# A change to a kernel

A Trainium2 kernel in raw Bass. Each change is traced through the code before it is run; then its result is given, and at the end why.

## The inputs

From the reference program:

~~~python
D_MODEL = 1024
BATCH = 1
SEQ = 256
DEPTH = 2
CHUNK = 64
HEAD_DIM = 64
ATT_HEADS = 8
ATT_KV_HEADS = 2
ATT_GROUP = ATT_HEADS // ATT_KV_HEADS
WINDOW = 128
WIN_CHUNKS = WINDOW // CHUNK
RET_HEADS = 4
RET_QK_DIM = 64
RET_V_DIM = 128
D_ATT = ATT_HEADS * HEAD_DIM
D_KV = ATT_KV_HEADS * HEAD_DIM
D_RQK = RET_HEADS * RET_QK_DIM
D_RET = RET_HEADS * RET_V_DIM
D_MIX = D_ATT + D_RET
D_IN = D_ATT + 2 * D_KV + 2 * D_RQK + 2 * D_RET
SPLIT_POINTS = [D_ATT, D_ATT + D_KV, D_ATT + 2 * D_KV, D_ATT + 2 * D_KV + D_RQK,
                D_ATT + 2 * D_KV + 2 * D_RQK, D_ATT + 2 * D_KV + 2 * D_RQK + D_RET]
N_BUCKETS = 32
MAX_DISTANCE = 128
D_FF = 2816
N_EXPERTS = 8
TOP_K = 2
N_DENSE = (DEPTH + 1) // 2
N_MOE = DEPTH // 2
EPS = 1e-6
NEG = -1e30
kernel_name = "hybrid_swa_sink_retention_moe_block"
f32 = jnp.float32
_drawn_inputs = setup_inputs
def setup_inputs(seed: int = 0) -> dict:
    key = jax.random.key(seed)
    ks = jax.random.split(key, 16)
    nrm = lambda k, shape, scale: jax.random.normal(k, shape, f32) * scale
    return {
        "x": nrm(ks[0], (BATCH, SEQ, D_MODEL), 1.0),
        "ln_mix": 1.0 + nrm(ks[1], (DEPTH, D_MODEL), 0.02),
        "w_in": nrm(ks[2], (DEPTH, D_MODEL, D_IN), D_MODEL ** -0.5),
        "w_out": nrm(ks[3], (DEPTH, D_MIX, D_MODEL), D_MIX ** -0.5),
        "rel_bias_table": nrm(ks[4], (N_BUCKETS, ATT_HEADS), 0.5),
        "sinks": nrm(ks[5], (DEPTH, ATT_HEADS), 1.0),
        "ln_ffn": 1.0 + nrm(ks[6], (DEPTH, D_MODEL), 0.02),
        "ffn_w_gate": nrm(ks[7], (N_DENSE, D_MODEL, D_FF), D_MODEL ** -0.5),
        "ffn_w_up": nrm(ks[8], (N_DENSE, D_MODEL, D_FF), D_MODEL ** -0.5),
        "ffn_w_down": nrm(ks[9], (N_DENSE, D_FF, D_MODEL), D_FF ** -0.5),
        "router_w": nrm(ks[10], (N_MOE, D_MODEL, N_EXPERTS), D_MODEL ** -0.5),
        "exp_w_gate": nrm(ks[11], (N_MOE, N_EXPERTS, D_MODEL, D_FF), D_MODEL ** -0.5),
        "exp_w_up": nrm(ks[12], (N_MOE, N_EXPERTS, D_MODEL, D_FF), D_MODEL ** -0.5),
        "exp_w_down": nrm(ks[13], (N_MOE, N_EXPERTS, D_FF, D_MODEL), D_FF ** -0.5),
        "ln_final": 1.0 + nrm(ks[14], (D_MODEL,), 0.02),
    }
def setup_inputs(seed=0):
    import zlib
    import numpy as np
    out = dict(_drawn_inputs(seed))
    spreads = {}
    factors = {'sinks': 3.158, 'ln_final': 2.878}
    for name, (base, spread) in spreads.items():
        noise = np.random.default_rng([zlib.crc32(name.encode()), seed]).standard_normal(out[name].shape)
        drawn = base * np.exp(spread * noise) if base else spread * noise
        out[name] = __import__('jax').numpy.asarray(drawn.astype(out[name].dtype))
    for name, factor in factors.items():
        out[name] = (out[name] * factor).astype(out[name].dtype)
    return out
~~~

## The kernel

This version passes the check below. Parts that the changes do not touch are left out, as marked.

~~~python
from contextlib import ExitStack
import numpy as np
import concourse.bass as bass
from concourse import mybir
F32 = mybir.dt.float32
F32R = mybir.dt.float32r
I32 = mybir.dt.int32
ALU = mybir.AluOpType
ACT = mybir.ActivationFunctionType
AX = mybir.AxisListType.X
P = 128
SEQ, D_MODEL, DEPTH = 256, 1024, 2
TT = SEQ // P
DK = D_MODEL // P
CHUNK, HEAD_DIM = 64, 64
NCH = SEQ // CHUNK
ATT_HEADS, KV_HEADS = 8, 2
PAIRS = ATT_HEADS // 2
RET_HEADS, RET_V = 4, 128
D_ATT = ATT_HEADS * HEAD_DIM
D_IN = 2304
COL_K, COL_V = 512, 640
COL_RQ, COL_RV, COL_RG = 768, 1280, 1792
N_BUCKETS, MAX_DISTANCE = 32, 128
D_FF = 2816
N_EXPERTS = 8
N_PAIRS = N_EXPERTS // 2
EPS = 1e-6
NEG = -1e30
REL = 192
UNIT = 2048
ALIGN = 128
PIECE = UNIT // 2
RING = 11
HIGHS, LOWS = 6, 3
IN_N = 256
IN_UNITS = D_IN // IN_N
OUT_UNITS = DK // 2
FC = 256
NJ = D_FF // FC
FT = D_FF // P
GU_UNITS = 2 * NJ
DOWN_UNITS = FT // 2
FFN_UNITS = GU_UNITS + DOWN_UNITS
FFN_PIECES = 2 * FFN_UNITS
GU_PIECES = 2 * GU_UNITS
MIX_UNITS = IN_UNITS + OUT_UNITS
MIX_PIECES = 2 * MIX_UNITS
FRONT_UNITS = 2 * MIX_UNITS + FFN_UNITS
FRONT_PIECES = 2 * FRONT_UNITS
IN_PIECES = 2 * IN_UNITS
E_CHUNKS = [(512 * c, 512) for c in range(5)] + [(2560, 256)]
NC = len(E_CHUNKS)
GATE_WHOLE = {7: (0, 1), 23: (2, 3), 35: (4,), 43: (5,)}
UP_WHOLE = {15: (0, 1), 31: (2, 3), 39: (4,), 43: (5,)}
TURNED = {17: 0, 18: 1, 33: 2, 34: 3, 41: 4, 45: 5}
PICK_TURN = 20
EARLY = 3
WARM_COPY, WARM_CHOICE, WARM_MARK = 2, 10, 5
START_BUSY, FIRST_BUSY = 8, 6
PROB_TURN, RET_TURN, ATT_OUT, RET_OUT, YR_TURN = 12, 13, 14, 17, 20
RET_SCORE = {15: (0, 1), 16: (2, 3)}
EXP_CHUNKS = {7: (0, 1), 8: (2, 3)}
SPREAD_BANKS = (4, 5, 6, 7)
C_ID, C_IOTA, C_TRI, C_ONE, C_DEC = 0, 128, 256, 384, 512
C_COS = C_DEC + RET_HEADS * 256
C_SIN = C_COS + TT * 64
C_RANK = C_SIN + TT * 64
C_ALL = C_RANK + TT * N_EXPERTS
CHOSEN = 1000.0
def constants():
    c = np.zeros((P, C_ALL), np.float32)
    n = np.arange(P)
    c[:, C_ID:C_ID + P] = np.eye(P)
    c[:, C_IOTA:C_IOTA + P] = CHOSEN + n[None, :]
    c[:, C_TRI:C_TRI + P] = n[:, None] < n[None, :]
    c[:, C_ONE:C_ONE + P] = 1.0
    diff = np.arange(256)[None, :] - n[:, None]
    for h in range(RET_HEADS):
        gamma = 1.0 - 2.0 ** (-5.0 - h)
        c[:, C_DEC + 256 * h:C_DEC + 256 * (h + 1)] = np.where(
            diff >= 0, np.exp(np.log(gamma) * np.maximum(diff, 0)), 0.0) / 8.0
    angle = (1.0 / (np.float32(10000.0) ** np.linspace(0, 1, 32, dtype=np.float32))).astype(np.float32)
    theta = (np.arange(SEQ, dtype=np.float32)[:, None] * np.repeat(angle, 2)[None, :]).astype(np.float32)
    sign = np.tile([-1.0, 1.0], 32)
    for t in range(TT):
        rows = theta[t * P:(t + 1) * P].astype(np.float64)
        c[:, C_COS + 64 * t:C_COS + 64 * (t + 1)] = np.cos(rows)
        c[:, C_SIN + 64 * t:C_SIN + 64 * (t + 1)] = np.sin(rows) * sign
        c[:, C_RANK + 8 * t:C_RANK + 8 * (t + 1)] = np.arange(8, 0, -1)
    return c
def bucket_rows():
    rel = np.arange(REL) - 127
    half = N_BUCKETS // 2
    exact = half // 2
    dist = np.abs(rel)
    ratio = np.log(np.maximum(dist, 1).astype(np.float32) / np.float32(exact)).astype(np.float32)
    large = exact + (ratio / np.float32(np.log(MAX_DISTANCE / exact)) * np.float32(half - exact)).astype(np.int32)
    bucket = np.where(rel > 0, half, 0) + np.where(dist < exact, dist, np.minimum(large, half - 1))
    return (np.arange(N_BUCKETS)[:, None] == bucket[None, :]).astype(np.float32)
class Chain:
    def __init__(self, eng, sem):
        self.eng, self.sem, self.n = eng, sem, 0
# ... lines 104 to 107 left out
    def also(self, ins):
        self.n += 1
        ins.then_inc(self.sem, 1)
def trunk(nc, x, ln_mix, w_in, w_out, rel_bias_table, sinks, ln_ffn, ffn_w_gate, ffn_w_up, ffn_w_down,
          router_w, exp_w_gate, exp_w_up, exp_w_down, ln_final, consts, buckets, out):
    with ExitStack() as ctx:
        def sb(name, shape, dt=F32):
            return ctx.enter_context(nc.sbuf_tensor(name, shape, dt))
        def sem(name):
            return ctx.enter_context(nc.semaphore(name))
        gain_col = sb("gain_col", [P, 4 * DK])
        cst = sb("cst", [P, C_ALL])
        bias = sb("bias", [P, PAIRS, 128])
        rstd = sb("rstd", [P, 3, 2])
# ... lines 122 to 134 left out
        esink = sb("esink", [P, 16])
        rden = sb("rden", [P, 16])
        posx = sb("posx", [P, TT, 16])
        gatex = sb("gatex", [P, TT, 16])
        rstd_e = sb("rstd_e", [P, 2])
        table_first = sb("table_first", [P, 1])
        passes_i = sb("passes_i", [P, 1], I32)
        rw_sb = sb("rw_sb", [P, DK, N_EXPERTS])
# ... lines 143 to 149 left out
        x_sb = sb("x_sb", [P, TT, D_MODEL])
# ... lines 151 to 154 left out
        def at(name, offset, shape, dt=F32):
            return nc.alloc_sbuf_tensor_at(name, shape, dt, offset=base_of + offset)
# ... lines 157 to 189 left out
        hid_e = at("hid_e", 30720, [P, 2, 512])
        pick = at("pick", 47104, [P, TT, 2 * P], F32R)
        xg_lo = at("xg_lo", 38912, [P, TT, D_MODEL], F32R)
        oe_hi = at("oe_hi", 30720, [P, D_MODEL], F32R)
        oe_lo = at("oe_lo", 34816, [P, D_MODEL], F32R)
        psum = ctx.enter_context(nc.psum_tensor("psum", [P, 8, 512], F32))
        def bank(b):
            return psum[:, b, :]
        def turned(n, k):
# ... lines 199 to 203 left out
        def proj_bank(layer, u, t):
            return 4 + (2 * u + t + 2 * layer) % 4
        def gate_chunk(c):
            b, col = (c % 2, 0) if c < 5 else (1, 0)
            return psum[:, b, col:col + E_CHUNKS[c][1]]
        def up_chunk(c):
            b, col = (2 + c % 2, 0) if c < 5 else (1, 256)
            return psum[:, b, col:col + E_CHUNKS[c][1]]
# ... lines 212 to 219 left out
        iota = cst[:, C_IOTA:C_IOTA + P]
        tri = cst[:, C_TRI:C_TRI + P]
        ones = cst[:, C_ONE:C_ONE + P]
        skew = nc.dram_tensor("skew", [ATT_HEADS, 64, REL], F32, kind="Internal").ap()
        first_landed = sem("first_landed")
        raw_landed = [sem(f"raw_landed{s}") for s in range(RING)]
        hi_made = sem("hi_made")
        lo_vec = sem("lo_vec")
        piece_used = sem("piece_used")
# ... lines 229 to 238 left out
        rstd_made = sem("rstd_made")
# ... lines 240 to 251 left out
        x_added = sem("x_added")
# ... lines 253 to 257 left out
        e_gate, e_hid = sem("e_gate"), sem("e_hid")
        e_turned, e_hi, e_lo = sem("e_turned"), sem("e_hi"), sem("e_lo")
        picked, gathered, g_hi, g_lo = sem("picked"), sem("gathered"), sem("g_hi"), sem("g_lo")
        pick_turned, put_ready = sem("pick_turned"), sem("put_ready")
        down_half = sem("down_half")
        oe_hi_made, oe_lo_made, spread = sem("oe_hi_made"), sem("oe_lo_made"), sem("spread")
        rstd_gathered, rstd_e_made = sem("rstd_gathered"), sem("rstd_e_made")
        out_made0, out_made1, out_written = sem("out_made0"), sem("out_made1"), sem("out_written")
        zeros_made = sem("zeros_made")
        vec_links, pool_links = sem("vec_links"), sem("pool_links")
        front = []
        for layer in range(DEPTH):
# ... lines 270 to 274 left out
        def landed_by(kind):
            return 32 if kind == "gu" else 16
        front_landed, front_total = [], [0] * RING
        for u, (kind, _, _) in enumerate(front):
# ... lines 279 to 287 left out
        def high_slot(p):
            return w_hi[:, (p - FRONT_PIECES) % HIGHS, :]
        def low_slot(p):
            return w_lo[:, (p - FRONT_PIECES) % LOWS, :]
        def raw_piece(slot, half):
            return raw[:, slot, half * PIECE:(half + 1) * PIECE]
# ... lines 294 to 311 left out
        def high_part_e(act, i, q):
            if q >= FFN_PIECES:
                return
            slot = e_slot[q // 2]
            if q % 2 == 0:
                act.wait_ge(raw_landed[slot], e_total[slot] * i + (front_total[slot] + e_landed[q // 2]))
            act.wait_ge(piece_used, FFN_PIECES * i + (FRONT_PIECES + q - HIGHS + 1))
            nc.scalar.activation(w_hi[:, q % HIGHS, :], raw_piece(slot, q % 2), ACT.Copy).then_inc(hi_made, 1)
        def low_part_e(eng, i, q):
            if q >= FFN_PIECES:
                return
            eng.wait_ge(hi_made, FFN_PIECES * i + (FRONT_PIECES + q + 1))
            eng.wait_ge(piece_used, FFN_PIECES * i + (FRONT_PIECES + q - LOWS + 1))
            eng.tensor_tensor(w_lo[:, q % LOWS, :], raw_piece(e_slot[q // 2], q % 2),
                              w_hi[:, q % HIGHS, :].bitcast(F32), ALU.subtract).then_inc(lo_vec, 1)
# ... lines 327 to 415 left out
        def _(pool):
            pool.dma_start(sink_all[:], sinks.rearrange("l h -> (l h)").partition_broadcast(P)).then_inc(sinks_landed, 16)
            def rope(layer, part):
                u = 3 + part
                pool.wait_ge(proj_act, IN_UNITS * layer + u + 1)
                pool.wait_ge(proj_vec, IN_UNITS * layer + u + 1)
                if part == 0:
                    pool.wait_ge(qk_turned, layer + 1)
                    pool.wait_ge(c_landed, 16)
                for t in range(TT):
                    src = proj[:, t, u * IN_N:(u + 1) * IN_N].rearrange("p (h d) -> p h d", d=64)
                    dst = proj[:, t, part * IN_N:(part + 1) * IN_N].rearrange("p (h d) -> p h d", d=64)
                    tmp = rope_tmp[:, t * IN_N:(t + 1) * IN_N].rearrange("p (h d) -> p h d", d=64)
                    cos = cst[:, C_COS + 64 * t:C_COS + 64 * (t + 1)].unsqueeze(1).to_broadcast([P, 4, 64])
                    sin = cst[:, C_SIN + 64 * t:C_SIN + 64 * (t + 1)].unsqueeze(1).to_broadcast([P, 4, 64])
                    pool.tensor_tensor(dst, src, cos, ALU.mult).then_inc(pool_links, 1)
                    pool.tensor_tensor(tmp[:, :, 0::2], src[:, :, 1::2], sin[:, :, 0::2], ALU.mult).then_inc(pool_links, 1)
                    pool.tensor_tensor(tmp[:, :, 1::2], src[:, :, 0::2], sin[:, :, 1::2], ALU.mult).then_inc(pool_links, 1)
                    done = TT * (2 * layer + part) + t + 1
                    pool.wait_ge(pool_links, 3 * done)
                    pool.tensor_tensor(dst, dst, tmp, ALU.add).then_inc(roped, 1)
                    pool.wait_ge(roped, done)
            first = 0
            for layer in range(DEPTH):
                for s in range(MIX_PIECES):
                    if layer == 0 and s == 3:
                        pool.dma_start(rw_sb[:], router_w[0].rearrange("(k p) e -> p k e", p=P)).then_inc(rw_landed, 16)
                    if s == 5:
                        pool.wait_ge(skew_written, 16)
                        pool.wait_ge(piece_used, first + 1)
                        pool.memset(score[:, 0, :, 0:64], NEG).then_inc(pad_ready, 1)
                    if s == 7:
                        rope(layer, 0)
                    if s == 9:
                        rope(layer, 1)
                    if layer == 1 and s == RET_OUT:
                        pool.wait_ge(att_done, 2)
                        pool.dma_start(gain[:], ln_ffn[1].partition_broadcast(P)).then_inc(gain_landed, 16)
                first += MIX_PIECES + FFN_PIECES
            pool.wait_ge(xg_made, TT)
            pool.dma_start(gain_last, ln_final.partition_broadcast(P)).then_inc(gain_landed, 16)
            pool.wait_ge(route_ready, 1)
            n = pool.value_load(passes_i[0:1, 0:1], min_val=1, max_val=2)
            pool.wait_ge(gain_landed, 32)
            pool.wait_ge(x_added, n * (4 * N_EXPERTS) + 11)
            pool.tensor_tensor(xg[:, 0, :], x_sb[:, 0, :], gain_last, ALU.mult).then_inc(xg_made, 1)
        @block.scalar
        def _(act):
# ... lines 464 to 612 left out
            def gather_high(v, b):
                act.wait_ge(gathered, 4 * v + (b + 1))
                nc.scalar.activation(aT_hi[:, 2 * b:2 * b + 2, :], bank(b).rearrange("p (k t) -> p k t", k=2), ACT.Copy).then_inc(g_hi, 1)
            act.wait_ge(route_ready, 1)
            n_pass = act.value_load(passes_i[0:1, 0:1], min_val=1, max_val=2)
            def output_high(o, last=False, o_pass=0):
                for b in range(2):
                    if last and b == 0:
                        act.wait_ge(down_half, o_pass + 1)
                    else:
                        act.wait_ge(piece_used, FFN_PIECES * o + (FRONT_PIECES + FFN_PIECES))
                    nc.scalar.activation(oe_hi[:, 512 * b:512 * (b + 1)], bank(6 + b), ACT.Copy).then_inc(oe_hi_made, 1)
            def act_expert(r, e):
                i, v, j = N_EXPERTS * r + e, N_PAIRS * r + e // 2, e % 2
                for q in range(EARLY if e == 0 else 0, HIGHS):
                    if e == 0 and q == EARLY:
                        for b in range(4):
                            gather_high(v, b)
                    if e > 0 and j == 0 and q in (2, 3):
                        gather_high(v, q)
                    if e > 0 and q == HIGHS - 1:
                        output_high(i - 1)
                    high_part_e(act, i, q)
                for q in range(FFN_PIECES):
                    for c in GATE_WHOLE.get(q, ()):
                        act.wait_ge(piece_used, FFN_PIECES * i + (FRONT_PIECES + q + 1))
                        if c == 0:
                            act.wait_ge(rstd_e_made, v + 1)
                        if c >= 2:
                            act.wait_ge(e_turned, NC * i + (c - 1))
                        nc.scalar.activation(hid_e[:, c % 2, 0:E_CHUNKS[c][1]], gate_chunk(c), ACT.Silu, scale=rstd_e[:, j:j + 1]).then_inc(e_gate, 1)
                    if q in TURNED:
                        c = TURNED[q]
                        act.wait_ge(e_turned, NC * i + (c + 1))
                        col, width = E_CHUNKS[c]
                        nc.scalar.activation(heT_hi[:, col // P:(col + width) // P, :],
                                             psum[:, 4 + c % 2, 0:width].rearrange("p (k t) -> p k t", t=P), ACT.Copy).then_inc(e_hi, 1)
                    if q == PICK_TURN:
                        act.wait_ge(pick_turned, i + 1)
                        nc.scalar.activation(put[:], psum[:, 6, 0:TT * P], ACT.Copy).then_inc(put_ready, 1)
                    if j == 1 and e < N_EXPERTS - 1 and q in (57, 59):
                        gather_high(v + 1, (q - 57) // 2)
                    high_part_e(act, i, q + HIGHS)
            with act.Fori(0, n_pass) as r:
                with act.If(r > 0):
                    for q in range(EARLY):
                        high_part_e(act, N_EXPERTS * r, q)
                with act.Else():
                    pass
                for e in range(N_EXPERTS):
                    act_expert(r, e)
                output_high(N_EXPERTS * r + N_EXPERTS - 1, True, r)
            nc.scalar.activation(table_first[:], rstd[:, 0, 0:1], ACT.Sqrt)
            for half in range(2):
                for t in range(TT):
                    cols = slice(512 * half, 512 * (half + 1))
                    act.wait_ge(x_added, n_pass * (4 * N_EXPERTS) + (9 + 2 * half + t))
                    nc.scalar.activation(squares[:, t, cols], x_sb[:, t, cols], ACT.Square,
                                         accum_out=ssum_end[:, half, t:t + 1]).then_inc(squared, 1)
            act.wait_ge(var_made, 5)
# ... lines 673 to 677 left out
        def _(dve):
# ... lines 679 to 860 left out
            def wide(c):
                return c.unsqueeze(2).to_broadcast([P, TT, N_EXPERTS])
# ... lines 863 to 882 left out
            def mark_slots(i):
                for t in range(TT):
                    for j in range(2):
                        slot = posx[:, t, i + j:i + j + 1] if isinstance(i, int) else posx[:, t, bass.ds(i + j, 1)]
                        dve.tensor_scalar(pick[:, t, j * P:(j + 1) * P], iota, slot, None, ALU.is_equal).then_inc(picked, 1)
            def gather_low(v, b):
                dve.wait_ge(g_hi, 4 * v + (b + 1))
                dve.tensor_tensor(aT_lo[:, 2 * b:2 * b + 2, :], bank(b).rearrange("p (k t) -> p k t", k=2),
                                  aT_hi[:, 2 * b:2 * b + 2, :].bitcast(F32), ALU.subtract).then_inc(g_lo, 1)
            def rstd_low(v):
                dve.wait_ge(rstd_gathered, v + 1)
                dve.tensor_copy(rstd_e[:], psum[:, 5, 300:302]).then_inc(rstd_e_made, 1)
            def output_low(o):
                for b in range(2):
                    dve.wait_ge(oe_hi_made, 2 * o + (b + 1))
                    cols = slice(512 * b, 512 * (b + 1))
                    dve.tensor_tensor(oe_lo[:, cols], bank(6 + b), oe_hi[:, cols].bitcast(F32), ALU.subtract).then_inc(oe_lo_made, 1)
            def add_output(o):
                dve.wait_ge(x_added, 4 * o + 12)
                for half in range(2):
                    for t in range(TT):
                        dve.wait_ge(spread, 4 * o + (2 * half + t + 1))
                        xs = x_sb[:, t, 512 * half:512 * (half + 1)]
                        dve.scalar_tensor_tensor(out=xs, in0=bank(SPREAD_BANKS[2 * t + half]), scalar=gatex[:, t, bass.ds(o, 1)], in1=xs,
                                                 op0=ALU.mult, op1=ALU.add).then_inc(x_added, 1)
            mark_slots(0)
            link(dve.tensor_scalar(passes_f[:], passes_f[:], float(P), 1.0, ALU.is_gt, ALU.add))
# ... lines 910 to 921 left out
            link(dve.tensor_tensor(part2, e2, part1, ALU.mult))
            link.also(dve.tensor_tensor(gates, hot1, wide(part1), ALU.mult))
            link(dve.tensor_tensor(tmp, hot2, wide(part2), ALU.mult))
            for r in range(2):
                link.also(dve.tensor_tensor(gatex[:, :, 8 * r:8 * r + 8], gates, tmp, ALU.add))
            dve.wait_ge(route_ready, 1)
            n_pass = dve.value_load(passes_i[0:1, 0:1], min_val=1, max_val=2)
            def vec_expert(r, e):
                i, v, j = N_EXPERTS * r + e, N_PAIRS * r + e // 2, e % 2
                for q in range(1 if e == 0 else 0, LOWS):
                    low_part_e(dve, i, q)
                if j == 0:
                    rstd_low(v)
                if e > 0:
                    output_low(i - 1)
                for q in range(FFN_PIECES):
                    if e > 0 and q == 3:
                        add_output(i - 1)
                    for c in UP_WHOLE.get(q, ()):
                        dve.wait_ge(piece_used, FFN_PIECES * i + (FRONT_PIECES + q + 1))
                        dve.wait_ge(e_gate, NC * i + (c + 1))
                        part = hid_e[:, c % 2, 0:E_CHUNKS[c][1]]
                        dve.scalar_tensor_tensor(out=part, in0=up_chunk(c), scalar=rstd_e[:, j:j + 1], in1=part,
                                                 op0=ALU.mult, op1=ALU.mult).then_inc(e_hid, 1)
                    if q in TURNED:
                        c = TURNED[q]
                        dve.wait_ge(e_hi, NC * i + (c + 1))
                        col, width = E_CHUNKS[c]
                        cols = slice(col // P, (col + width) // P)
                        dve.tensor_tensor(heT_lo[:, cols, :], psum[:, 4 + c % 2, 0:width].rearrange("p (k t) -> p k t", t=P),
                                          heT_hi[:, cols, :].bitcast(F32), ALU.subtract).then_inc(e_lo, 1)
                    if j == 1 and e < N_EXPERTS - 1 and q == 48:
                        dve.wait_ge(pick_turned, i + 1)
                        mark_slots(i + 1)
                    if j == 1 and e < N_EXPERTS - 1 and q in (58, 60):
                        gather_low(v + 1, (q - 58) // 2)
                    low_part_e(dve, i, q + LOWS)
                    if j == 0 and q < 2:
                        gather_low(v, 2 + q)
            with dve.Fori(0, n_pass) as r:
                with dve.If(r > 0):
                    dve.wait_ge(pick_turned, N_EXPERTS * r)
                    mark_slots(N_EXPERTS * r)
                    for b in range(2):
                        gather_low(N_PAIRS * r, b)
                    low_part_e(dve, N_EXPERTS * r, 0)
                with dve.Else():
                    pass
                for e in range(N_EXPERTS):
                    vec_expert(r, e)
                output_low(N_EXPERTS * r + N_EXPERTS - 1)
                add_output(N_EXPERTS * r + N_EXPERTS - 1)
            dve.wait_ge(x_added, n_pass * (4 * N_EXPERTS) + 12)
            dve.wait_ge(gain_landed, 32)
            dve.wait_ge(squared, 4 * TT + 4)
            link(dve.tensor_tensor(ssum[:], ssum_end[:, 0, :], ssum_end[:, 1, :], ALU.add))
# ... lines 978 to 986 left out
        def _(pe):
            def turn(dst, src):
                return pe.matmul(dst, src, ident, is_transpose=True, start=True, stop=True, skip_group_check=True)
            def mm(dst, a, b, start, stop):
                return pe.matmul(dst, a, b, start=start, stop=stop, skip_group_check=True)
# ... lines 992 to 1006 left out
            def piece(p, products, i=None, each=False, tiles=None):
                r = p if i is not None else p - FRONT_PIECES
                high, low = w_hi[:, r % HIGHS, :], w_lo[:, r % LOWS, :]
                if i is None:
                    pe.wait_ge(hi_made, p + 1)
                else:
                    pe.wait_ge(hi_made, FFN_PIECES * i + (FRONT_PIECES + p + 1))
                for n, (dst, hi, lo, cols, start, stop) in enumerate(products):
                    if tiles:
                        pe.wait_ge(h_hi, tiles[n])
                        pe.wait_ge(h_lo, tiles[n])
                    mm(dst, hi, high[:, cols], start, False)
                    mm(dst, lo, high[:, cols], False, False)
                if i is None:
                    pe.wait_ge(lo_vec, p + 1)
                else:
                    pe.wait_ge(lo_vec, FFN_PIECES * i + (FRONT_PIECES + p + 1))
                for n, (dst, hi, lo, cols, start, stop) in enumerate(products):
                    ins = mm(dst, hi, low[:, cols], False, stop)
                    if each and n < len(products) - 1:
                        ins.then_inc(product_out, 1)
                ins.then_inc(piece_used, 1)
# ... lines 1029 to 1225 left out
            def gather(count):
                pe.wait_ge(picked, count)
                for part, t in ((0, 0), (0, 1), (1, 0), (1, 1)):
                    if part == 1:
                        pe.wait_ge(xg_lo_made, t + 1)
                    for k in range(DK):
                        dst = psum[:, k // 2, (k % 2) * SEQ:(k % 2 + 1) * SEQ]
                        tokens = (xg_lo if part else xg_hi)[:, t, k * P:(k + 1) * P]
                        first_one, last_one = part == t == k % 2 == 0, part == t == k % 2 == 1
                        ins = mm(dst, tokens, pick[:, t, :], first_one, last_one)
                        if last_one:
                            ins.then_inc(gathered, 1)
                for j in range(2):
                    for t in range(TT):
                        ins = mm(psum[:, 5, 300 + j:301 + j], pick[:, t, j * P:(j + 1) * P].bitcast(F32), rstd[:, 2, t:t + 1], j == t == 0,
                                 j == t == 1)
                ins.then_inc(rstd_gathered, 1)
            def spread_out(o, v):
                pe.wait_ge(rstd_e_made, v + 1)
                for half in range(2):
                    for t in range(TT):
                        if t == 0:
                            pe.wait_ge(oe_hi_made, 2 * o + (half + 1))
                            pe.wait_ge(oe_lo_made, 2 * o + (half + 1))
                        cols = slice(512 * half, 512 * (half + 1))
                        b = SPREAD_BANKS[2 * t + half]
                        mm(bank(b), put[:, t * P:(t + 1) * P], oe_hi[:, cols], True, False)
                        mm(bank(b), put[:, t * P:(t + 1) * P], oe_lo[:, cols], False, True).then_inc(spread, 1)
            pe.wait_ge(rstd_made, 4)
            pe.wait_ge(xg_hi_made, TT)
            gather(4)
            pe.wait_ge(route_ready, 1)
# ... lines 1258 to 1275 left out
            def tensor_expert(r, e):
                i, v, j = N_EXPERTS * r + e, N_PAIRS * r + e // 2, e % 2
                mine = slice(j * P, (j + 1) * P)
                for q in range(FFN_PIECES):
# ... lines 1280 to 1292 left out
                        piece(q, prods, i=i)
                    else:
                        ft = q - GU_PIECES
                        if ft == 0:
                            pe.wait_ge(put_ready, i + 1)
                        if ft % 4 == 0:
                            pe.wait_ge(e_hi, NC * i + (ft // 4 + 1))
                            pe.wait_ge(e_lo, NC * i + (ft // 4 + 1))
                        prods = []
                        for half in range(2):
                            prods.append((bank(6 + half), heT_hi[:, ft, :], heT_lo[:, ft, :],
                                          slice(512 * half, 512 * (half + 1)), ft == 0, ft == FT - 1))
                        piece(q, prods, i=i)
                    if e > 0 and q == 3:
                        spread_out(i - 1, v)
                    if q in TURNED:
                        c = TURNED[q]
                        pe.wait_ge(e_hid, NC * i + (c + 1))
                        if c == 0:
                            pe.wait_ge(x_added, 4 * i + 12)
                        if c >= 2:
                            pe.wait_ge(e_hi, NC * i + (c - 1))
                            pe.wait_ge(e_lo, NC * i + (c - 1))
                        for k in range(E_CHUNKS[c][1] // P):
                            ins = turn(psum[:, 4 + c % 2, k * P:(k + 1) * P], hid_e[:, c % 2, k * P:(k + 1) * P])
                        ins.then_inc(e_turned, 1)
                    if q == PICK_TURN:
                        for t in range(TT):
                            ins = turn(psum[:, 6, t * P:(t + 1) * P], pick[:, t, mine].bitcast(F32))
                        ins.then_inc(pick_turned, 1)
# ... lines 1323 to 1325 left out
                        gather(4 * v + 8)
            with pe.Fori(0, n_pass) as r:
                with pe.If(r > 0):
                    pe.wait_ge(x_added, (4 * N_EXPERTS) * r + 12)
                    gather(4 * N_PAIRS * r + 4)
                with pe.Else():
                    pass
                for e in range(N_EXPERTS):
                    tensor_expert(r, e)
                spread_out(N_EXPERTS * r + N_EXPERTS - 1, N_PAIRS * r + N_PAIRS - 1)
_INS = ["x", "ln_mix", "w_in", "w_out", "rel_bias_table", "sinks", "ln_ffn", "ffn_w_gate", "ffn_w_up", "ffn_w_down",
        "router_w", "exp_w_gate", "exp_w_up", "exp_w_down", "ln_final"]
def kernel(**inputs):
    import concourse.bacc as bacc
    from concourse.bass_utils import run_bass_kernel_spmd
    nc = bacc.Bacc("TRN2", target_bir_lowering=False, num_devices=1)
    arrays = {f"in_{name}": np.ascontiguousarray(inputs[name]) for name in _INS}
    arrays["const_tables"] = constants()
    arrays["const_buckets"] = bucket_rows()
    args = [nc.dram_tensor(name, a.shape, mybir.dt.from_np(a.dtype), kind="ExternalInput").ap() for name, a in arrays.items()]
    out = nc.dram_tensor("out", (1, SEQ, D_MODEL), F32, kind="ExternalOutput").ap()
    trunk(nc, *args, out)
    r = run_bass_kernel_spmd(nc, [arrays], core_ids=[0])
    return r.results[0]["out"]
~~~

## The check

Each version is built for the chip and then run in the instruction-level simulator with its race detector on. The run must end, and the outputs must be finite and agree with the reference within bounds. A version can fail by a data race, a semaphore race, a deadlock, NaN or inf, wrong values, a read of memory that it has not written, or a refusal by the build. The simulator fills memory that was never written with NaN and refuses most reads of bytes that still belong to an earlier tile.

## Change 1, to the kernel above

~~~diff
--- before.py
+++ after.py
@@ -5,6 +5,7 @@
 F32 = mybir.dt.float32
 F32R = mybir.dt.float32r
 I32 = mybir.dt.int32
+U32 = mybir.dt.uint32
 ALU = mybir.AluOpType
 ACT = mybir.ActivationFunctionType
 AX = mybir.AxisListType.X
@@ -66,8 +67,13 @@
 C_COS = C_DEC + RET_HEADS * 256
 C_SIN = C_COS + TT * 64
 C_RANK = C_SIN + TT * 64
-C_ALL = C_RANK + TT * N_EXPERTS
+C_ROW = C_RANK + TT * N_EXPERTS
+C_ALL = C_ROW + TT
 CHOSEN = 1000.0
+ROWS = 2 * SEQ
+NO_ROW = 4096.0
+LAST = N_EXPERTS - 1
+BACK = {10: 0, 18: 1, 26: 2, 34: 3}
 def constants():
     c = np.zeros((P, C_ALL), np.float32)
     n = np.arange(P)
@@ -88,6 +94,7 @@
         c[:, C_COS + 64 * t:C_COS + 64 * (t + 1)] = np.cos(rows)
         c[:, C_SIN + 64 * t:C_SIN + 64 * (t + 1)] = np.sin(rows) * sign
         c[:, C_RANK + 8 * t:C_RANK + 8 * (t + 1)] = np.arange(8, 0, -1)
+        c[:, C_ROW + t] = t * P + n - NO_ROW
     return c
 def bucket_rows():
     rel = np.arange(REL) - 127
@@ -109,7 +116,7 @@
         self.n += 1
         ins.then_inc(self.sem, 1)
 def trunk(nc, x, ln_mix, w_in, w_out, rel_bias_table, sinks, ln_ffn, ffn_w_gate, ffn_w_up, ffn_w_down,
-          router_w, exp_w_gate, exp_w_up, exp_w_down, ln_final, consts, buckets, out):
+          router_w, exp_w_gate, exp_w_up, exp_w_down, ln_final, consts, buckets, zeros, out):
     with ExitStack() as ctx:
         def sb(name, shape, dt=F32):
             return ctx.enter_context(nc.sbuf_tensor(name, shape, dt))
@@ -135,8 +142,10 @@
         esink = sb("esink", [P, 16])
         rden = sb("rden", [P, 16])
         posx = sb("posx", [P, TT, 16])
-        gatex = sb("gatex", [P, TT, 16])
-        rstd_e = sb("rstd_e", [P, 2])
+        info = sb("info", [P, TT, N_EXPERTS, 3])
+        info_e = sb("info_e", [P, 2, 2, 3])
+        row_f = sb("row_f", [P, 2, 2])
+        row_e = sb("row_e", [P, 2, 2], U32)
         table_first = sb("table_first", [P, 1])
         passes_i = sb("passes_i", [P, 1], I32)
         rw_sb = sb("rw_sb", [P, DK, N_EXPERTS])
@@ -192,6 +201,8 @@
         xg_lo = at("xg_lo", 38912, [P, TT, D_MODEL], F32R)
         oe_hi = at("oe_hi", 30720, [P, D_MODEL], F32R)
         oe_lo = at("oe_lo", 34816, [P, D_MODEL], F32R)
+        oe = at("oe", 34816, [P, D_MODEL])
+        back = at("back", 34816, [P, D_MODEL])
         psum = ctx.enter_context(nc.psum_tensor("psum", [P, 8, 512], F32))
         def bank(b):
             return psum[:, b, :]
@@ -220,6 +231,7 @@
         iota = cst[:, C_IOTA:C_IOTA + P]
         tri = cst[:, C_TRI:C_TRI + P]
         ones = cst[:, C_ONE:C_ONE + P]
+        scratch = nc.dram_tensor("scratch", [2 * ROWS, D_MODEL], F32, kind="Internal").ap()
         skew = nc.dram_tensor("skew", [ATT_HEADS, 64, REL], F32, kind="Internal").ap()
         first_landed = sem("first_landed")
         raw_landed = [sem(f"raw_landed{s}") for s in range(RING)]
@@ -260,6 +272,8 @@
         picked, gathered, g_hi, g_lo = sem("picked"), sem("gathered"), sem("g_hi"), sem("g_lo")
         pick_turned, put_ready = sem("pick_turned"), sem("put_ready")
         down_half = sem("down_half")
+        info_ready, oe_made, scattered = sem("info_ready"), sem("oe_made"), sem("scattered")
+        scratch_cleared, back_landed, back_added = sem("scratch_cleared"), sem("back_landed"), sem("back_added")
         oe_hi_made, oe_lo_made, spread = sem("oe_hi_made"), sem("oe_lo_made"), sem("spread")
         rstd_gathered, rstd_e_made = sem("rstd_gathered"), sem("rstd_e_made")
         out_made0, out_made1, out_written = sem("out_made0"), sem("out_made1"), sem("out_written")
@@ -438,6 +452,9 @@
             first = 0
             for layer in range(DEPTH):
                 for s in range(MIX_PIECES):
+                    if layer == 0 and s == 5:
+                        for r in range(2):
+                            pool.dma_start(scratch[r * ROWS:(r + 1) * ROWS, :], zeros).then_inc(scratch_cleared, 16)
                     if layer == 0 and s == 3:
                         pool.dma_start(rw_sb[:], router_w[0].rearrange("(k p) e -> p k e", p=P)).then_inc(rw_landed, 16)
                     if s == 5:
@@ -456,8 +473,22 @@
             pool.dma_start(gain_last, ln_final.partition_broadcast(P)).then_inc(gain_landed, 16)
             pool.wait_ge(route_ready, 1)
             n = pool.value_load(passes_i[0:1, 0:1], min_val=1, max_val=2)
+            pool.wait_ge(scratch_cleared, 32)
+            with pool.Fori(0, n) as r:
+                for e in range(LAST):
+                    v, j = e // 2, e % 2
+                    pool.wait_ge(rstd_e_made, N_PAIRS * r + v + 1)
+                    pool.wait_ge(oe_made, 2 * LAST * r + (2 * e + 2))
+                    pool.indirect_dma_start(scratch, bass.IndirectOffsetOnAxis(ap=row_e[:, v % 2, j:j + 1], axis=0), oe[:], None,
+                                            bounds_check=2 * ROWS - 1, oob_is_err=False).then_inc(scattered, 16)
+                pool.wait_ge(scattered, 16 * LAST * r + 16 * LAST)
+                rows = scratch.rearrange("(r m p) d -> r m p d", r=2, p=P)
+                for m in range(4):
+                    if m > 0:
+                        pool.wait_ge(back_added, 4 * r + m)
+                    pool.dma_start(back[:], rows[bass.ds(r, 1), m, :, :].rearrange("r p d -> p (r d)")).then_inc(back_landed, 16)
             pool.wait_ge(gain_landed, 32)
-            pool.wait_ge(x_added, n * (4 * N_EXPERTS) + 11)
+            pool.wait_ge(x_added, n * 4 + 11)
             pool.tensor_tensor(xg[:, 0, :], x_sb[:, 0, :], gain_last, ALU.mult).then_inc(xg_made, 1)
         @block.scalar
         def _(act):
@@ -615,12 +646,20 @@
                 nc.scalar.activation(aT_hi[:, 2 * b:2 * b + 2, :], bank(b).rearrange("p (k t) -> p k t", k=2), ACT.Copy).then_inc(g_hi, 1)
             act.wait_ge(route_ready, 1)
             n_pass = act.value_load(passes_i[0:1, 0:1], min_val=1, max_val=2)
-            def output_high(o, last=False, o_pass=0):
+            def output_scaled(r, e):
+                v, j = e // 2, e % 2
+                act.wait_ge(piece_used, FFN_PIECES * (N_EXPERTS * r + e) + (FRONT_PIECES + FFN_PIECES))
+                if e > 0:
+                    act.wait_ge(scattered, 16 * LAST * r + 16 * e)
                 for b in range(2):
-                    if last and b == 0:
-                        act.wait_ge(down_half, o_pass + 1)
+                    nc.scalar.activation(oe[:, 512 * b:512 * (b + 1)], bank(6 + b), ACT.Copy,
+                                         scale=info_e[:, v % 2, j, 1:2]).then_inc(oe_made, 1)
+            def output_high(r):
+                for b in range(2):
+                    if b == 0:
+                        act.wait_ge(down_half, r + 1)
                     else:
-                        act.wait_ge(piece_used, FFN_PIECES * o + (FRONT_PIECES + FFN_PIECES))
+                        act.wait_ge(piece_used, FFN_PIECES * N_EXPERTS * r + (FRONT_PIECES + FFN_PIECES * N_EXPERTS))
                     nc.scalar.activation(oe_hi[:, 512 * b:512 * (b + 1)], bank(6 + b), ACT.Copy).then_inc(oe_hi_made, 1)
             def act_expert(r, e):
                 i, v, j = N_EXPERTS * r + e, N_PAIRS * r + e // 2, e % 2
@@ -631,7 +670,7 @@
                     if e > 0 and j == 0 and q in (2, 3):
                         gather_high(v, q)
                     if e > 0 and q == HIGHS - 1:
-                        output_high(i - 1)
+                        output_scaled(r, e - 1)
                     high_part_e(act, i, q)
                 for q in range(FFN_PIECES):
                     for c in GATE_WHOLE.get(q, ()):
@@ -640,33 +679,35 @@
                             act.wait_ge(rstd_e_made, v + 1)
                         if c >= 2:
                             act.wait_ge(e_turned, NC * i + (c - 1))
-                        nc.scalar.activation(hid_e[:, c % 2, 0:E_CHUNKS[c][1]], gate_chunk(c), ACT.Silu, scale=rstd_e[:, j:j + 1]).then_inc(e_gate, 1)
+                        nc.scalar.activation(hid_e[:, c % 2, 0:E_CHUNKS[c][1]], gate_chunk(c), ACT.Silu, scale=info_e[:, e // 2 % 2, j, 0:1]).then_inc(e_gate, 1)
                     if q in TURNED:
                         c = TURNED[q]
                         act.wait_ge(e_turned, NC * i + (c + 1))
                         col, width = E_CHUNKS[c]
                         nc.scalar.activation(heT_hi[:, col // P:(col + width) // P, :],
                                              psum[:, 4 + c % 2, 0:width].rearrange("p (k t) -> p k t", t=P), ACT.Copy).then_inc(e_hi, 1)
-                    if q == PICK_TURN:
-                        act.wait_ge(pick_turned, i + 1)
+                    if e == LAST and q == PICK_TURN:
+                        act.wait_ge(pick_turned, r + 1)
                         nc.scalar.activation(put[:], psum[:, 6, 0:TT * P], ACT.Copy).then_inc(put_ready, 1)
                     if j == 1 and e < N_EXPERTS - 1 and q in (57, 59):
                         gather_high(v + 1, (q - 57) // 2)
                     high_part_e(act, i, q + HIGHS)
             with act.Fori(0, n_pass) as r:
                 with act.If(r > 0):
+                    act.wait_ge(scattered, 16 * LAST * r)
+                    act.wait_ge(spread, 4 * r)
                     for q in range(EARLY):
                         high_part_e(act, N_EXPERTS * r, q)
                 with act.Else():
                     pass
                 for e in range(N_EXPERTS):
                     act_expert(r, e)
-                output_high(N_EXPERTS * r + N_EXPERTS - 1, True, r)
+                output_high(r)
             nc.scalar.activation(table_first[:], rstd[:, 0, 0:1], ACT.Sqrt)
             for half in range(2):
                 for t in range(TT):
                     cols = slice(512 * half, 512 * (half + 1))
-                    act.wait_ge(x_added, n_pass * (4 * N_EXPERTS) + (9 + 2 * half + t))
+                    act.wait_ge(x_added, n_pass * 4 + (9 + 2 * half + t))
                     nc.scalar.activation(squares[:, t, cols], x_sb[:, t, cols], ACT.Square,
                                          accum_out=ssum_end[:, half, t:t + 1]).then_inc(squared, 1)
             act.wait_ge(var_made, 5)
@@ -889,21 +930,27 @@
                 dve.wait_ge(g_hi, 4 * v + (b + 1))
                 dve.tensor_tensor(aT_lo[:, 2 * b:2 * b + 2, :], bank(b).rearrange("p (k t) -> p k t", k=2),
                                   aT_hi[:, 2 * b:2 * b + 2, :].bitcast(F32), ALU.subtract).then_inc(g_lo, 1)
-            def rstd_low(v):
+            def slot_info(v, odd):
                 dve.wait_ge(rstd_gathered, v + 1)
-                dve.tensor_copy(rstd_e[:], psum[:, 5, 300:302]).then_inc(rstd_e_made, 1)
-            def output_low(o):
+                link.also(dve.tensor_copy(info_e[:, odd, :, :], psum[:, 5, 300:306].rearrange("p (j n) -> p j n", j=2)))
+                link(dve.tensor_scalar(row_f[:, odd, :], psum[:, 5, 302:306:3], NO_ROW, None, ALU.add))
+                dve.tensor_copy(row_e[:, odd, :], row_f[:, odd, :]).then_inc(rstd_e_made, 1)
+            def output_low(r):
                 for b in range(2):
-                    dve.wait_ge(oe_hi_made, 2 * o + (b + 1))
+                    dve.wait_ge(oe_hi_made, 2 * r + (b + 1))
                     cols = slice(512 * b, 512 * (b + 1))
                     dve.tensor_tensor(oe_lo[:, cols], bank(6 + b), oe_hi[:, cols].bitcast(F32), ALU.subtract).then_inc(oe_lo_made, 1)
-            def add_output(o):
-                dve.wait_ge(x_added, 4 * o + 12)
+            def add_back(r, m):
+                dve.wait_ge(back_landed, 64 * r + 16 * (m + 1))
+                xs = x_sb[:, m % 2, :]
+                dve.tensor_tensor(xs, back[:], xs, ALU.add).then_inc(back_added, 1)
+            def add_output(r):
+                dve.wait_ge(back_added, 4 * r + 4)
                 for half in range(2):
                     for t in range(TT):
-                        dve.wait_ge(spread, 4 * o + (2 * half + t + 1))
+                        dve.wait_ge(spread, 4 * r + (2 * half + t + 1))
                         xs = x_sb[:, t, 512 * half:512 * (half + 1)]
-                        dve.scalar_tensor_tensor(out=xs, in0=bank(SPREAD_BANKS[2 * t + half]), scalar=gatex[:, t, bass.ds(o, 1)], in1=xs,
+                        dve.scalar_tensor_tensor(out=xs, in0=bank(SPREAD_BANKS[2 * t + half]), scalar=info[:, t, LAST, 1:2], in1=xs,
                                                  op0=ALU.mult, op1=ALU.add).then_inc(x_added, 1)
             mark_slots(0)
             link(dve.tensor_scalar(passes_f[:], passes_f[:], float(P), 1.0, ALU.is_gt, ALU.add))
@@ -922,26 +969,29 @@
             link(dve.tensor_tensor(part2, e2, part1, ALU.mult))
             link.also(dve.tensor_tensor(gates, hot1, wide(part1), ALU.mult))
             link(dve.tensor_tensor(tmp, hot2, wide(part2), ALU.mult))
-            for r in range(2):
-                link.also(dve.tensor_tensor(gatex[:, :, 8 * r:8 * r + 8], gates, tmp, ALU.add))
+            link.also(dve.tensor_tensor(info[:, :, :, 1], gates, tmp, ALU.add))
+            for t in range(TT):
+                step = link if t == TT - 1 else link.also
+                step(dve.tensor_scalar(rest[:, t, :], mask[:, t, :], cst[:, C_ROW + t:C_ROW + t + 1], None, ALU.mult))
+            link.also(dve.scalar_tensor_tensor(out=info[:, :, :, 2], in0=hot2, scalar=float(SEQ), in1=rest, op0=ALU.mult, op1=ALU.add))
+            link(dve.tensor_copy(info[:, :, :, 0], wide(rstd[:, 2, :])))
+            dve.tensor_copy(table_first[:], info[:, 0, 0, 0:1]).then_inc(info_ready, 1)
             dve.wait_ge(route_ready, 1)
             n_pass = dve.value_load(passes_i[0:1, 0:1], min_val=1, max_val=2)
             def vec_expert(r, e):
                 i, v, j = N_EXPERTS * r + e, N_PAIRS * r + e // 2, e % 2
                 for q in range(1 if e == 0 else 0, LOWS):
                     low_part_e(dve, i, q)
-                if j == 0:
-                    rstd_low(v)
-                if e > 0:
-                    output_low(i - 1)
                 for q in range(FFN_PIECES):
-                    if e > 0 and q == 3:
-                        add_output(i - 1)
+                    if j == 0 and q == 3:
+                        slot_info(v, e // 2 % 2)
+                    if e == LAST and q in BACK:
+                        add_back(r, BACK[q])
                     for c in UP_WHOLE.get(q, ()):
                         dve.wait_ge(piece_used, FFN_PIECES * i + (FRONT_PIECES + q + 1))
                         dve.wait_ge(e_gate, NC * i + (c + 1))
                         part = hid_e[:, c % 2, 0:E_CHUNKS[c][1]]
-                        dve.scalar_tensor_tensor(out=part, in0=up_chunk(c), scalar=rstd_e[:, j:j + 1], in1=part,
+                        dve.scalar_tensor_tensor(out=part, in0=up_chunk(c), scalar=info_e[:, e // 2 % 2, j, 0:1], in1=part,
                                                  op0=ALU.mult, op1=ALU.mult).then_inc(e_hid, 1)
                     if q in TURNED:
                         c = TURNED[q]
@@ -951,7 +1001,6 @@
                         dve.tensor_tensor(heT_lo[:, cols, :], psum[:, 4 + c % 2, 0:width].rearrange("p (k t) -> p k t", t=P),
                                           heT_hi[:, cols, :].bitcast(F32), ALU.subtract).then_inc(e_lo, 1)
                     if j == 1 and e < N_EXPERTS - 1 and q == 48:
-                        dve.wait_ge(pick_turned, i + 1)
                         mark_slots(i + 1)
                     if j == 1 and e < N_EXPERTS - 1 and q in (58, 60):
                         gather_low(v + 1, (q - 58) // 2)
@@ -960,7 +1009,9 @@
                         gather_low(v, 2 + q)
             with dve.Fori(0, n_pass) as r:
                 with dve.If(r > 0):
-                    dve.wait_ge(pick_turned, N_EXPERTS * r)
+                    dve.wait_ge(pick_turned, r)
+                    link(dve.tensor_scalar(info[:, :, :, 2], info[:, :, :, 2], float(ROWS), None, ALU.add))
+                    dve.tensor_copy(table_first[:], info[:, 0, 0, 0:1]).then_inc(info_ready, 1)
                     mark_slots(N_EXPERTS * r)
                     for b in range(2):
                         gather_low(N_PAIRS * r, b)
@@ -969,9 +1020,9 @@
                     pass
                 for e in range(N_EXPERTS):
                     vec_expert(r, e)
-                output_low(N_EXPERTS * r + N_EXPERTS - 1)
-                add_output(N_EXPERTS * r + N_EXPERTS - 1)
-            dve.wait_ge(x_added, n_pass * (4 * N_EXPERTS) + 12)
+                output_low(r)
+                add_output(r)
+            dve.wait_ge(x_added, n_pass * 4 + 12)
             dve.wait_ge(gain_landed, 32)
             dve.wait_ge(squared, 4 * TT + 4)
             link(dve.tensor_tensor(ssum[:], ssum_end[:, 0, :], ssum_end[:, 1, :], ALU.add))
@@ -1235,13 +1286,14 @@
                         ins = mm(dst, tokens, pick[:, t, :], first_one, last_one)
                         if last_one:
                             ins.then_inc(gathered, 1)
+            def gather_info(r, e):
+                pe.wait_ge(info_ready, r + 1)
                 for j in range(2):
                     for t in range(TT):
-                        ins = mm(psum[:, 5, 300 + j:301 + j], pick[:, t, j * P:(j + 1) * P].bitcast(F32), rstd[:, 2, t:t + 1], j == t == 0,
-                                 j == t == 1)
+                        ins = mm(psum[:, 5, 300 + 3 * j:303 + 3 * j], pick[:, t, j * P:(j + 1) * P].bitcast(F32), info[:, t, e + j, :],
+                                 j == t == 0, j == t == 1)
                 ins.then_inc(rstd_gathered, 1)
-            def spread_out(o, v):
-                pe.wait_ge(rstd_e_made, v + 1)
+            def spread_out(o):
                 for half in range(2):
                     for t in range(TT):
                         if t == 0:
@@ -1251,7 +1303,6 @@
                         b = SPREAD_BANKS[2 * t + half]
                         mm(bank(b), put[:, t * P:(t + 1) * P], oe_hi[:, cols], True, False)
                         mm(bank(b), put[:, t * P:(t + 1) * P], oe_lo[:, cols], False, True).then_inc(spread, 1)
-            pe.wait_ge(rstd_made, 4)
             pe.wait_ge(xg_hi_made, TT)
             gather(4)
             pe.wait_ge(route_ready, 1)
@@ -1293,8 +1344,10 @@
                         piece(q, prods, i=i)
                     else:
                         ft = q - GU_PIECES
-                        if ft == 0:
-                            pe.wait_ge(put_ready, i + 1)
+                        if ft == 0 and e == LAST:
+                            pe.wait_ge(put_ready, r + 1)
+                        elif ft == 0 and e > 0:
+                            pe.wait_ge(oe_made, 2 * LAST * r + 2 * e)
                         if ft % 4 == 0:
                             pe.wait_ge(e_hi, NC * i + (ft // 4 + 1))
                             pe.wait_ge(e_lo, NC * i + (ft // 4 + 1))
@@ -1303,20 +1356,23 @@
                             prods.append((bank(6 + half), heT_hi[:, ft, :], heT_lo[:, ft, :],
                                           slice(512 * half, 512 * (half + 1)), ft == 0, ft == FT - 1))
                         piece(q, prods, i=i)
-                    if e > 0 and q == 3:
-                        spread_out(i - 1, v)
+                    if j == 0 and q == 1:
+                        gather_info(r, e)
                     if q in TURNED:
                         c = TURNED[q]
                         pe.wait_ge(e_hid, NC * i + (c + 1))
-                        if c == 0:
-                            pe.wait_ge(x_added, 4 * i + 12)
+                        if c == 0 and e == 0:
+                            pe.wait_ge(x_added, 4 * r + 12)
+                        if c in (0, 1) and j == 0:
+                            pe.wait_ge(rstd_e_made, v + 1)
                         if c >= 2:
                             pe.wait_ge(e_hi, NC * i + (c - 1))
                             pe.wait_ge(e_lo, NC * i + (c - 1))
                         for k in range(E_CHUNKS[c][1] // P):
                             ins = turn(psum[:, 4 + c % 2, k * P:(k + 1) * P], hid_e[:, c % 2, k * P:(k + 1) * P])
                         ins.then_inc(e_turned, 1)
-                    if q == PICK_TURN:
+                    if e == LAST and q == PICK_TURN:
+                        pe.wait_ge(oe_made, 2 * LAST * r + 2 * LAST)
                         for t in range(TT):
                             ins = turn(psum[:, 6, t * P:(t + 1) * P], pick[:, t, mine].bitcast(F32))
                         ins.then_inc(pick_turned, 1)
@@ -1326,13 +1382,13 @@
                         gather(4 * v + 8)
             with pe.Fori(0, n_pass) as r:
                 with pe.If(r > 0):
-                    pe.wait_ge(x_added, (4 * N_EXPERTS) * r + 12)
+                    pe.wait_ge(x_added, 4 * r + 12)
                     gather(4 * N_PAIRS * r + 4)
                 with pe.Else():
                     pass
                 for e in range(N_EXPERTS):
                     tensor_expert(r, e)
-                spread_out(N_EXPERTS * r + N_EXPERTS - 1, N_PAIRS * r + N_PAIRS - 1)
+                spread_out(r)
 _INS = ["x", "ln_mix", "w_in", "w_out", "rel_bias_table", "sinks", "ln_ffn", "ffn_w_gate", "ffn_w_up", "ffn_w_down",
         "router_w", "exp_w_gate", "exp_w_up", "exp_w_down", "ln_final"]
 def kernel(**inputs):
@@ -1342,6 +1398,7 @@
     arrays = {f"in_{name}": np.ascontiguousarray(inputs[name]) for name in _INS}
     arrays["const_tables"] = constants()
     arrays["const_buckets"] = bucket_rows()
+    arrays["const_zeros"] = np.zeros((ROWS, D_MODEL), np.float32)
     args = [nc.dram_tensor(name, a.shape, mybir.dt.from_np(a.dtype), kind="ExternalInput").ap() for name, a in arrays.items()]
     out = nc.dram_tensor("out", (1, SEQ, D_MODEL), F32, kind="ExternalOutput").ap()
     trunk(nc, *args, out)
~~~

### Trace

1. The diff, hunk by hunk.
 - Constants: `U32`, `C_ROW` (2 extra columns of `cst`), `ROWS=512`, `NO_ROW=4096`, `LAST=7`, `BACK`; `trunk` gains `zeros`.
 - SBUF: `gatex` and `rstd_e` go; `info`, `info_e`, `row_f`, `row_e` come; `oe` and `back` both sit at offset 34816.
 - DRAM `scratch` [1024, 1024]; six new semaphores.
 - Pool: two clears of `scratch`, then a `Fori` with 7 indirect scatters and 4 read-backs; the `x_added` scale becomes 4 per pass.
 - ACT: `output_scaled` for experts 0..6, `output_high(r)` for the last; scales from `info_e`; new waits under `If(r > 0)`; `put` only at expert 7.
 - DVE: `slot_info`, `add_back`, `add_output(r)`; `info` built before the loop; an `info` update under `If(r > 0)`; the `pick_turned` wait in `vec_expert` goes.
 - PE: `gather_info` into bank 5 columns 300:306; `spread_out(r)`; new `oe_made`, `rstd_e_made`, `x_added` waits; `rstd_made` wait removed.
 - Host: `const_zeros`.

2. Space and names. `info` takes 192 bytes against 128 for `gatex`; `info_e` 48, `row_f` 16, `row_e` 16, `cst` 8 more, minus 8 for `rstd_e`. These sizes themselves grow by under 200 bytes. The argument order `consts, buckets, zeros, out` matches the dictionary order. `rest` and `mask` are defined in lines left out.

3. Does `oe` collide with `hid_e`? `hid_e` covers 30720..34816, `oe_hi` the same bytes, and `oe`, `back`, `oe_lo` cover 34816..38912, where `xg_lo` starts. `oe` overlaps neither `hid_e` nor `xg_lo`. Within a pass, `output_scaled(e)` waits `scattered >= 112r + 16e`, so for e=1 it needs 16 and for e=6 it needs 96: every earlier scatter has landed. The pool waits 112 before writing `back`. `output_low` follows the four `add_back` calls on DVE and waits for `oe_hi_made`, which comes behind them through PE and ACT. The next pass waits `spread >= 4r`. These bytes are ordered.

4. Is the scatter's index stable? `row_e[:, v % 2]` is rewritten by the slot info two pairs later. PE reaches that `gather_info` only after expert 2v+3 waited `oe_made >= 14r + 2(2v+3)`, hence after output 2v+2, which waited for scatters 0..2v+1. For v=0 this is experts 0 and 1. Closed by `pe.wait_ge(oe_made, 2 * LAST * r + 2 * e)`.

5. Row values. A selected slot sums `t*128+n-4096` plus 256 for the second choice; `slot_info` adds 4096, giving 0..511. An empty slot gives 4096, above `bounds_check` 1023, with `oob_is_err=False`. Values below 2^24 are exact in the VectorE's fp32. Pass 1 adds 512. The two halves are cleared by DMAs awaited at 32.

6. Bank 5. `gather_info` starts only at j=t=0; that clears the bank's written bits, and the first write at j=1 overwrites, as the Trainium skill's PSUM page describes for disjoint columns under one first flag. Chunk 1 of the turning reuses bank 5, and `pe.wait_ge(rstd_e_made, v + 1)` before chunks 0 and 1 protects the DVE read. For experts 2, 4 and 6, the previous expert's chunk 5 was released at the latest at ft=20 by `e_hi` and `e_lo`. Ordering holds provided `rstd_e_made` arrives.

7. Removed waits. `rstd_made` 4 is replaced for the gather by `info_ready`, incremented after `info[:, :, :, 0]` was copied from `rstd[:, 2, :]`. The `pick_turned` wait before `mark_slots(i+1)` guarded `pick` against the PE turning. Experts 1, 3 and 5 no longer turn it. Their `gather_info` readers are covered by DVE having waited `rstd_gathered` in the same pair.

8. Does `rstd_e_made` arrive? `slot_info` runs:
 `link.also(dve.tensor_copy(info_e...))`
 `link(dve.tensor_scalar(row_f...))`
 `dve.tensor_copy(row_e...).then_inc(rstd_e_made, 1)`
 The counter of `Chain` is a Python attribute: `self.n += 1` in `also` happens while the program is built, not while it runs. `__call__` is left out, but the class keeps `eng`, `sem`, `n`, and the calls rely on it to order a producer before its consumer, as in `part2` after `part1`; the printed uses imply one increment and a wait for `n`. The binding of `link` to DVE and `vec_links` is also not printed, though it is its evident use.

9. Count it through the loop. Let N be `n` and the semaphore value after `link(dve.tensor_copy(info[:, :, :, 0], ...))`. The next instructions traced inside `dve.Fori` are:
 `with dve.If(r > 0):` ... `link(dve.tensor_scalar(info[:, :, :, 2], ..., float(ROWS), ...))`.
 At build time this makes n = N+1. `with dve.Else(): pass` adds no matching increment.
 Then `vec_expert(r, 0)` is traced. At q=3, j=0, `slot_info` raises n to N+2 with `also` and to N+3 with `link`, so the wait emitted is for N+3.

10. Run it at r=0. The condition `r > 0` is false, so the `info` update is skipped and the semaphore stays N. The two instructions of `slot_info` raise it to N+2. The wait asks for N+3. Could another increment supply it? Only DVE's own chain uses `vec_links` in the printed loop, and DVE is stopped at this wait; the next link is behind it. `mark_slots` increments `picked`, not `vec_links`. `Fori` with `n_pass` of 1 or 2 always starts at r=0, so the routing counts do not matter.

11. What stalls. DVE never issues the `row_e` copy, so `rstd_e_made` stays 0. PE blocks at q=17 on `rstd_e_made` 1, or sooner as pieces run out, since `low_part_e` stands behind the DVE wait. ACT blocks at its `c == 0` wait, and the pool at its first scatter's wait. All four compute queues stop.

12. A later weakness of the same kind: a middle trip, expert 2 at r=0, and the last, expert 6, would carry the same surplus of one; at r=1 the waits name build-time counts already passed by pass 0, so they would no longer order `info_e` and `row_f`. Neither point is reached. A fault met before expert 0's q=3, such as an alias of `rest`, `mask` or an early `table_first` write, would need lines not printed; nothing shown points to one.

13. Weighing. The surplus build-time count is met on every schedule in the first trip, before any scatter. The rest of the new synchronisation closes. The forecast is that DVE waits forever for a `vec_links` value that the skipped branch was to provide, and the run ends in a deadlock. The remaining doubt is the unseen body of `__call__`.

Verdict before the run: it deadlocks (chance of passing: 5 in 100).

### Result

The version deadlocked.

~~~text
DeadlockException: Deadlock detected!
simulate(): machine quiescent with 11 timeline(s) still parked — deadlock:
  Core 0: DVE waits for an instruction of its own.
  The program has branches, so an instruction said to be still to come may never run.
  Core 0: DVE is stuck at I-5671 (TensorCopy, kernel.py:937): vec_links (Sem217) is 86 and must be >= 87. DVE I-5564 (TensorScalarPtr, kernel.py:1013) adds 1 on each pass of its loop, and DVE is stuck in that loop at I-5671; 13 more instructions would add to it.
  Core 0: ACT is stuck at I-1670 (Activation, kernel.py:333): piece_used (Sem114) is 124 and must be >= 125. PE I-11791 (Matmult, kernel.py:1042) adds 1 on each pass of its loop, and PE is stuck in that loop at I-11865; 527 more instructions would add to it.
  Core 0: PL is stuck at I-17943 (FusedRegOps, just before kernel.py:482): rstd_e_made (Sem212) is 0 and must be >= 1. DVE I-5671 (TensorCopy, kernel.py:937) would add 1, but DVE is stuck at it; 3 more instructions would add to it.
  Core 0: SP is stuck at I-341 (DMACopy, kernel.py:402): lo_vec (Sem113) is 124 and must be >= 126. DVE I-5615 (TensorTensor, kernel.py:339) a
~~~

## Trying a fix

Steps 9 and 10 found it: DVE's `vec_links` is 86 and must be at least 87, the missing one being the skipped `float(ROWS)` link. Step 12's stale second pass needs the same cure: counts for `slot_info` that follow `v`, and no `link` in the loop.

~~~diff
--- before.py
+++ after.py
@@ -274,4 +274,5 @@
         down_half = sem("down_half")
         info_ready, oe_made, scattered = sem("info_ready"), sem("oe_made"), sem("scattered")
+        slot_links = sem("slot_links")
         scratch_cleared, back_landed, back_added = sem("scratch_cleared"), sem("back_landed"), sem("back_added")
         oe_hi_made, oe_lo_made, spread = sem("oe_hi_made"), sem("oe_lo_made"), sem("spread")
@@ -933,6 +934,7 @@
             def slot_info(v, odd):
                 dve.wait_ge(rstd_gathered, v + 1)
-                link.also(dve.tensor_copy(info_e[:, odd, :, :], psum[:, 5, 300:306].rearrange("p (j n) -> p j n", j=2)))
-                link(dve.tensor_scalar(row_f[:, odd, :], psum[:, 5, 302:306:3], NO_ROW, None, ALU.add))
+                dve.tensor_copy(info_e[:, odd, :, :], psum[:, 5, 300:306].rearrange("p (j n) -> p j n", j=2)).then_inc(slot_links, 1)
+                dve.tensor_scalar(row_f[:, odd, :], psum[:, 5, 302:306:3], NO_ROW, None, ALU.add).then_inc(slot_links, 1)
+                dve.wait_ge(slot_links, 2 * v + 2)
                 dve.tensor_copy(row_e[:, odd, :], row_f[:, odd, :]).then_inc(rstd_e_made, 1)
             def output_low(r):
@@ -1011,6 +1013,5 @@
                 with dve.If(r > 0):
                     dve.wait_ge(pick_turned, r)
-                    link(dve.tensor_scalar(info[:, :, :, 2], info[:, :, :, 2], float(ROWS), None, ALU.add))
-                    dve.tensor_copy(table_first[:], info[:, 0, 0, 0:1]).then_inc(info_ready, 1)
+                    dve.tensor_scalar(info[:, :, :, 2], info[:, :, :, 2], float(ROWS), None, ALU.add).then_inc(info_ready, 1)
                     mark_slots(N_EXPERTS * r)
                     for b in range(2):
~~~

Each `slot_info` adds two to `slot_links` and waits for `2 * v + 2`, right in either pass. The `info` update now raises `info_ready` itself, so no link is left in a branch or loop, and the `link` after the loop waits for its true count. One more semaphore is taken. The scatters, the read-back and the aliases of `rest` and `mask` have not run past this point and could hide a second fault; the printed orderings for them close. Chance of passing: 77 in 100.

The patched version passed the check.

The pass confirms that the wait in `slot_info` is now met; no hunk was tested alone, and the patched version was not run on a chip. It cures the fault and gives up only the branch's wait and its `table_first` copy. Whether the routing took a second pass is not shown.

## Why change 1 failed

The rule comes from the code: `self.n += 1` runs while the program is built, whereas the semaphore rises only when an instruction executes. In the starting kernel no printed `link` stood inside the DVE loop, so the two counts agreed. A chip would hang too (not run): the Trainium skill's page on debugging hangs lists unsatisfiable semaphore waits as a cause.

The trace in hindsight. Steps 9 and 10 decided it; with the message, their N is 84.

Step 11 is false in "ACT blocks at its `c == 0` wait". ACT is parked in `high_part_e`: FRONT_PIECES is 118, and 118+q-6+1=125 gives q=12, issued at loop q=6, before the q=7 wait. Its "PE blocks at q=17" carried "or sooner", and sooner holds: six pieces were used, 124-118.

Step 8 leaned on the unseen `__call__`; the message bears out its wait value. Step 5 leaned on the unseen `mask`, and the pass speaks for its row values. Step 12's stale counts at r=1 follow from the same arithmetic, except that "already passed by pass 0" is false for expert 6: its wait is for N+9, pass 0 would leave N+8, and the branch's own link at r=1 would add the last one. No run reached these counts in the failing version; the patched version has none, since its threshold follows `v`.

To carry over. When a helper that counts increments in Python is called inside a runtime `If` or `Fori`, compare the count at build with the increments executed on the first trip, branch skipped, on the second trip, and at the next wait after the branch or loop.
